# A change to a kernel

A Trainium2 kernel in Tile. Each change is traced through the code before it is run; then its result is given, and at the end why.

## The inputs

From the reference program:

~~~python
D_MODEL = 1024
BATCH = 1
SEQ = 512
DEPTH = 1
DEC_BATCH = 8
DEC_SEQ = 4
PAST_LEN = 1024
PAGE_SIZE = 128
HEAD_DIM = 64
NSA_HEADS = 8
NSA_KV_HEADS = 2
NSA_GROUP = NSA_HEADS // NSA_KV_HEADS
CMP_LEN = 32
CMP_STRIDE = 16
CMP_RATIO = CMP_LEN // CMP_STRIDE
CMP_HIDDEN = 64
SLC_BLOCK = 64
SLC_RATIO = SLC_BLOCK // CMP_STRIDE
N_SELECT = 16
WINDOW = 512
Q_BLOCK = 128
N_KV_SLOTS = 6
GLA_HEADS = 4
GLA_DK = 64
GLA_DV = 128
GLA_LOWRANK = 16
GLA_NORMALIZER = 16.0
GLA_CHUNK = 32
N_BUCKETS = 32
MAX_DISTANCE = 128
D_FF = ((8 * D_MODEL + 767) // 768) * 256
D_PLE = 256
EPS = 1e-6
NEG_INF = -1e30
FORCED_SCORE = 1e9
NSA_Q_DIM = NSA_HEADS * HEAD_DIM
NSA_KV_DIM = N_KV_SLOTS * NSA_KV_HEADS * HEAD_DIM
NSA_GATE_DIM = 3 * NSA_HEADS
GLA_QK_DIM = GLA_HEADS * GLA_DK
GLA_V_DIM = GLA_HEADS * GLA_DV
MIX_WIDTH = NSA_Q_DIM + GLA_V_DIM
IN_SPLITS = (NSA_Q_DIM, NSA_KV_DIM, NSA_GATE_DIM, GLA_QK_DIM, GLA_QK_DIM, GLA_V_DIM, GLA_LOWRANK, GLA_V_DIM)
IN_DIM = sum(IN_SPLITS)
~~~

The reference program's inputs, by name, type and shape:

~~~text
x_prompt: float32 [1, 512, 1024]
x_sample: float32 [8, 4, 1024]
cache_nsa_kv: float32 [1, 80, 128, 4, 2, 64]
cache_win_kv: float32 [1, 8, 512, 2, 2, 64]
state_gla: float32 [1, 8, 4, 64, 128]
page_table: int32 [8, 8]
p_prompt: float32 [1, 1, 512, 256]
p_sample: float32 [1, 8, 4, 256]
norm_mix: float32 [1, 1024]
w_in: float32 [1, 1024, 2856]
cmp_pe: float32 [1, 2, 32, 64]
cmp_w1: float32 [1, 2, 2048, 64]
cmp_w2: float32 [1, 2, 64, 64]
w_gk: float32 [1, 16, 256]
b_gk: float32 [1, 256]
gla_norm: float32 [1, 128]
w_o: float32 [1, 1024, 1024]
norm_ffn: float32 [1, 1024]
w_gate: float32 [1, 1024, 2816]
w_up: float32 [1, 1024, 2816]
w_down: float32 [1, 2816, 1024]
w_ple: float32 [1, 256, 1024]
norm_ple: float32 [1, 1024]
w_ple_gate: float32 [1, 1024, 1024]
rel_bias: float32 [32, 8]
norm_final: float32 [1024]
~~~

## The kernel

This version passes the check below. Parts that the changes do not touch are left out, as marked.

~~~python
from contextlib import ExitStack, nullcontext
import numpy as np
import concourse.bass as bass
import concourse.tile as tile
from concourse import mybir
from concourse._compat import with_exitstack
F32 = mybir.dt.float32
F32R = mybir.dt.float32r
I32 = mybir.dt.int32
AF = mybir.ActivationFunctionType
ALU = mybir.AluOpType
AX = mybir.AxisListType
D = 1024
SEQ = 512
NB = 8
NT = 4
NS = NB * NT
TT = SEQ + NS
PT, SC, NP = 2, 2, 6
HALF = ((0, 256), (256, TT))
KT = D // 128
NFF = 22
EPS = 1e-6
BIG = 1e30
FM_GLA = ("qg0", "qg1", "kg0", "kg1", "gg0", "gg1", "gg2", "gg3", "gl")
FM_NSA = ("kc", "vc", "ks", "kw", "q0", "q1", "q2", "q3")
FM = FM_GLA + FM_NSA
@with_exitstack
def kernel_body(ctx: ExitStack, tc: tile.TileContext, i: dict, o: dict):
    nc = tc.nc
    PE, ACT, DVE, POOL, SP = nc.tensor, nc.scalar, nc.vector, nc.gpsimd, nc.sync
    PSUM = bass.MemoryType.PSUM
    def pool(name, bufs=1, space=None, stack=ctx, side=None):
        kw = {"reuse_waits": "tile"}
        if space is not None:
            kw["space"] = space
        if side is not None:
            kw["side"] = side
        return stack.enter_context(tc.tile_pool(name=name, bufs=bufs, **kw))
    cst = pool("cst")
# ... lines 41 to 43 left out
    pe, sp = [None], [None]
    def mm(out, lhsT, rhs, start=True, stop=True):
        pe[0] = PE.matmul(out, lhsT, rhs, start=start, stop=stop)
    def proj_ps(name="pj"):
        return psp.tile([128, 512], F32, name=name, tag="pj")
    def load_x(t, hf):
        c0, c1 = HALF[hf]
        for k in range(0, KT, 4):
            SP.dma_start(t[:, k:k + 4, c0:c1], i["xT"][:, k:k + 4, c0:c1])
    def const(name, shape, dtype=F32, src=None):
        t = cst.tile(list(shape), dtype, name="c_" + name)
        SP.dma_start(t, i[name] if src is None else src)
        return t
    ones = cst.tile([128, 128], F32, name="ones")
    DVE.memset(ones, 1.0)
    mhalf = cst.tile([128, 4], F32, name="mhalf")
    DVE.memset(mhalf, -0.5)
    gcols = cst.tile([128, 4, KT], F32, name="gcols")
    pt = cst.tile([1, 64], I32, name="pt")
    ptb = cst.tile([128, 64], I32, name="ptb")
    pidx = cst.tile([128, 64], I32, name="pidx")
    issued = []
    def gather_page(dst, n, src):
        POOL.indirect_dma_start(out=dst, out_offset=None, in_=src.rearrange("a p c -> (a p) c"),
                                in_offset=bass.IndirectOffsetOnAxis(ap=pidx[:, n:n + 1], axis=0))
    def load_page(dst, n, src):
        def go():
            v = SP.value_load(pt[0:1, n:n + 1], min_val=0, max_val=src.shape[0] - 1)
            return SP.dma_start(dst, src[bass.ds(v, 1)].rearrange("a p c -> p (a c)"))
        if len(issued) < 4:
            issued.append(go())
        else:
            with tc.issue_after(issued[-4].ins):
                issued.append(go())
    third, count = [], [0, 0, 0]
    def fetch(src, n):
        own, b = (third[0], 1) if third and count[1] % 3 == 0 else (wp, 2)
        raw = own.tile([128, 1024], F32, name="wraw", bufs=b)
        count[1] += 1
        sp[0] = SP.dma_start(raw[:, :n], src)
        return raw
    def load_w(src, n, lo=None, dst=None, raw=None):
        raw = fetch(src, n) if raw is None else raw
        if dst is None:
            count[0] += 1
            own, b = (third[0], 1) if third and count[0] % 3 == 0 else (wp, 2)
            dst = [own.tile([128, 1024], F32R, name=name, bufs=b) for name in ("wh", "wl")]
        wh, wl = dst
        if lo is POOL:
            POOL.tensor_scalar(wh[:, :n], raw[:, :n], 1.0, 0.0, op0=ALU.mult, op1=ALU.add)
        else:
            ACT.copy(wh[:, :n], raw[:, :n])
        if lo is POOL:
            POOL.tensor_tensor(wl[:, :n], raw[:, :n], wh[:, :n], op=ALU.subtract)
        else:
            DVE.tensor_sub(wl[:, :n], raw[:, :n], wh[:, :n])
        return wh, wl
    def acc3(ps, n, w, wk, xh, xl, xk, hf, start, stop):
        c0, c1 = HALF[hf]
        wh, wl = w
        s = slice(wk * 128, (wk + 1) * 128)
        mm(ps[:, :n], wh[:, s], xh[:, xk, c0:c1], start=start, stop=False)
        mm(ps[:, :n], wh[:, s], xl[:, xk, c0:c1], start=False, stop=False)
        mm(ps[:, :n], wl[:, s], xh[:, xk, c0:c1], start=False, stop=stop)
    def proj(nk, xh, xl, hf, w):
        c0, c1 = HALF[hf]
        ps = proj_ps()
        for k in range(nk):
            acc3(ps, c1 - c0, w, k, xh, xl, k, hf, k == 0, k == nk - 1)
        return ps
    def sq_add(scr, acc, x, first):
        n = x.shape[-1]
        if first:
            ACT.activation(acc[:, :n], x, AF.Square)
        else:
            s = scr.tile([128, 288], F32, name="sq", bufs=2)
            ACT.activation(s[:, :n], x, AF.Square)
            DVE.tensor_add(acc[:, :n], acc[:, :n], s[:, :n])
    def rstd(scr, psn, accs, hf):
# ... lines 123 to 127 left out
        a = scr.tile([128, 4], F32, name="pst", bufs=2)
        r = scr.tile([128, 4], F32, name="prs", bufs=2)
        dg = scr.tile([128, 288], F32, name="ndg", bufs=2)
        for b, m, e in ((0, 128, 2), (2, 32, 3))[:hf + 1]:
            DVE.tensor_scalar(a[0:m, b:e], st[0:m, 2 * b:2 * e:2], 1.0 / D, EPS, op0=ALU.mult, op1=ALU.add)
            POOL.tensor_tensor(r[0:m, b:e], a[0:m, b:e], mhalf[0:m, b:e], op=ALU.pow)
            for z in range(b, e):
                DVE.tensor_scalar_mul(dg[0:m, 128 * z:128 * z + m], ident[0:m, 0:m], r[0:m, z:z + 1])
        return dg
    def bcast(psn, dg, hf):
        bc = psn("bc")
        mm(bc[:, 0:256], ones, dg[:, 0:256])
        if hf:
            mm(bc[:, 256:288], ones[0:32, :], dg[0:32, 256:288])
        return bc
    def norm_split(scr, h, bc, hf, g, xh, xl):
        c0, c1 = HALF[hf]
        n = c1 - c0
        r = scr.tile([128, 288], F32, name="nrs", bufs=2)
        ACT.copy(r[:, :n], bc[:, :n])
        for k in range(KT):
            t = scr.tile([128, 288], F32, name="xn", bufs=3)
            gk = gcols[:, g, k:k + 1]
            last = (POOL if k % 2 else DVE).tensor_tensor(t[:, :n], h[:, k, c0:c1], r[:, :n], op=ALU.mult)
            ACT.activation(xh[:, k, c0:c1], t[:, :n], AF.Copy, scale=gk)
            DVE.scalar_tensor_tensor(xl[:, k, c0:c1], t[:, :n], gk, xh[:, k, c0:c1], op0=ALU.mult, op1=ALU.subtract)
        return last, r
    nsa = ctx.enter_context(ExitStack())
    op_ = pool("op", stack=nsa)
    qF = op_.tile([128, NB, 32], F32, name="qF")
    POOL.memset(qF, 0.0)
    KTl = op_.tile([128, NB, 72], F32, name="KTl")
    VT = op_.tile([72, NB, 128], F32, name="VT")
    VCH = op_.tile([32, 2, 2, 64], F32R, name="VCH")
    GT = op_.tile([128, 4, 24], F32, name="GT")
    gate = [op_.tile([128, 4], F32, name=f"gate{z}") for z in range(2)]
    glr = op_.tile([64, TT], F32, name="glr")
    vnew = drp.tile([NS, 256], F32, name="vnew")
    biasd = drp.tile([128, 712], F32, name="biasd")
    lsd = drp.tile([128, 5, 256], F32, name="lsd")
    att_ = ctx.enter_context(ExitStack())
    ak = pool("ak", stack=att_)
    KD = [[ak.tile([128, 1056], F32R, name=f"KD{z}{g}") for g in range(2)] for z in range(2)]
    VHL = ak.tile([128, 4, 4, 2, 64], F32R, name="VHL")
    bia = ak.tile([128, 2496], F32, name="bia")
    band = bia[:, 0:2048].rearrange("p (h c) -> p h c", h=8)
    cb = bia[:, 2048:2496].rearrange("p (h c) -> p h c", h=8)
    rowv = ak.tile([128, 1], F32, name="rowv")
    psa = pool("psa", space=PSUM, stack=att_)
    def g1(name="g1"):
        return psa.tile([128, 512], F32, name=name, tag="sc", bufs=SC)
    xpool = ctx.enter_context(ExitStack())
    xp = pool("xp", stack=xpool, side="right")
    inp = ctx.enter_context(ExitStack())
    xh = xp.tile([128, KT, TT], F32R, name="xh")
    xl = xp.tile([128, KT, TT], F32R, name="xl")
    gx = pool("gx", stack=inp, side="right")
    xt = gx.tile([128, KT * TT], F32, name="x", tag="x")
    x = xt.rearrange("p (k t) -> p k t", k=KT)
    cpool = ctx.enter_context(ExitStack())
    cp = pool("cp", stack=cpool, side="right")
    first = ctx.enter_context(ExitStack())
    tp_ = pool("tp", stack=first)
    early = ctx.enter_context(ExitStack())
    np_ = pool("np", stack=early)
    SP.dma_start(gcols, i["gcols"])
    r_kc = fetch(i["win_fm"][FM.index("kc")], 1024)
    load_x(x, 0)
    load_x(x, 1)
    ident = const("ident", (128, 128))
    r_vc = fetch(i["win_fm"][FM.index("vc")], 1024)
    w_kc = load_w(None, 1024, raw=r_kc)
    xu = [np_.tile([128, KT, TT], F32R, name="xu" + z) for z in "hl"]
    for hf in range(2):
        c0, c1 = HALF[hf]
        for k in range(KT):
            gk, v = gcols[:, 0, k:k + 1], x[:, k, c0:c1]
            ACT.activation(xu[0][:, k, c0:c1], v, AF.Copy, scale=gk)
            DVE.scalar_tensor_tensor(xu[1][:, k, c0:c1], v, gk, xu[0][:, k, c0:c1], op0=ALU.mult, op1=ALU.subtract)
    w_vc = load_w(None, 1024, raw=r_vc)
    rb = []
    def input_norm(hf):
        c0, c1 = HALF[hf]
        n = c1 - c0
        sq = [np_.tile([128, 288], F32, name="sq", bufs=5) for _ in range(KT)]
        for k in range(KT):
            if k % 2:
                ACT.activation(sq[k][:, :n], x[:, k, c0:c1], AF.Square)
                DVE.tensor_add(sq[k][:, :n], sq[k - 1][:, :n], sq[k][:, :n])
            else:
                POOL.tensor_tensor(sq[k][:, :n], x[:, k, c0:c1], x[:, k, c0:c1], op=ALU.mult)
            if k % 4 == 3:
                DVE.tensor_add(sq[k][:, :n], sq[k - 2][:, :n], sq[k][:, :n])
        dg = rstd(np_, g1, sq[3::4], hf)
        return norm_split(np_, x, bcast(g1, dg, hf), hf, 0, xh, xl)
    def scaled(t, hf):
        c0, c1 = HALF[hf]
        DVE.tensor_mul(t[:, c0:c1], t[:, c0:c1], rb[hf][:, :c1 - c0])
    w1 = cp.tile([128, 2, 8, 128], F32, name="w1")
    SP.dma_start(w1, i["w1"])
    w2 = cp.tile([128, 64], F32, name="w2")
    SP.dma_start(w2, i["w2"])
    cpv = cp.tile([128, 2, 8, 66], F32, name="cpv")
    SP.dma_start(cpv[:, :, :, 64:66], i["pe"])
    hA = cp.tile([128, NB * 128 + 64], F32, name="hA")
    peb = cp.tile([128, 1], F32, name="peb")
    def page_block(b):
        pg = xc[:, 2048 * (b % 2):2048 * (b % 2) + 2048].rearrange("p (j c) -> p j c", j=8)
        with tc.issue_after(last.ins):
            for j in range(8):
                if j % 2:
                    load_page(pg[:, j, :], b * 8 + j, i["pgc"])
                else:
                    gather_page(pg[:, j, :], b * 8 + j, i["pgc"])
        return pg
    pages = []
    def block(b):
        pg = pages[b]
        for s in range(2):
            ps = g1("cps")
            with tc.issue_after(pe[0].ins):
                for k in range(8):
                    c = s * 128 + k * 16
                    mm(ps[:, :128], w1[:, s, k, :], pg[:, :, c:c + 16], start=k == 0, stop=k == 7)
            tmp = cp.tile([64, 2, 64], F32, name="ctmp", bufs=2)
            r0 = s * 64
            dst = hA[r0:r0 + 64, b * 128:b * 128 + 128].rearrange("p (g n) -> p g n", g=2)
            pv = ps[:, :128].rearrange("p (j g n) -> p g j n", j=8, g=2)
            ACT.copy(tmp.rearrange("p g (j n) -> p g j n", n=8), pv[64:128])
            ACT.copy(dst.rearrange("p g (j n) -> p g j n", n=8), pv[0:64])
            DVE.tensor_add(dst[:, :, 0:63], dst[:, :, 0:63], tmp[:, :, 1:64])
        if b + 2 < NB:
            pages.append(page_block(b + 2))
    def gelu2(ct, y, h):
        DVE.tensor_scalar_add(h, h, peb[:, 0:1])
        ACT.activation(ct, h, AF.Square)
        DVE.tensor_scalar(ct, ct, 0.044715, 1.0, op0=ALU.mult, op1=ALU.add)
        DVE.tensor_mul(ct, ct, h)
        ACT.activation(ct, ct, AF.Tanh, scale=float(np.sqrt(2.0 / np.pi)))
        DVE.scalar_tensor_tensor(y, ct, 1.0, h, op0=ALU.add, op1=ALU.mult)
    def compress_prompt():
        h = hA[:, 1024:1088]
        for s in range(2):
# ... lines 271 to 274 left out
            tmp = cp.tile([64, 66], F32, name="ptmp", bufs=2)
# ... lines 276 to 281 left out
        ct = cp.tile([128, 64], F32, name="ctp")
        y = cp.tile([128, 64], F32, name="yp")
# ... lines 284 to 298 left out
    def compress_pages():
        cty = gx.tile([128, KT * TT], F32, name="cty", tag="x")
# ... lines 301 to 312 left out
    DVE.memset(glr, 1.0)
    def fm_tile(name, evac, w=None, lo=None, then=None, xs=None):
        w = w or load_w(i["win_fm"][FM.index(name)], 1024, lo)
        for hf in range(2):
            c0, c1 = HALF[hf]
            evac(proj(KT, *(xs or (xh, xl)), hf, w), hf, c0, c1, c1 - c0)
            if then:
                then(hf)
    def tm_group(gi, evac, lo=None, then=None):
        w = [load_w(i["win_tm"][gi, kk], 1024, lo) for kk in range(2)]
        for t in range(5):
            c0 = 128 * t if t < 4 else TT - 128
            ps = proj_ps()
            for k in range(KT):
                wh, wl = w[k // 4]
                s = slice((k % 4) * 256, (k % 4) * 256 + 256)
                x0, x1 = xh[:, k, c0:c0 + 128], xl[:, k, c0:c0 + 128]
                mm(ps[:, :256], x0, wh[:, s], start=k == 0, stop=False)
                mm(ps[:, :256], x0, wl[:, s], start=False, stop=False)
                mm(ps[:, :256], x1, wh[:, s], start=False, stop=k == KT - 1)
            evac(ps, t)
            if then:
                then(t)
    def ev_c(s):
        raw = cp.tile([128, TT], F32, name="kraw", bufs=2)
        def then():
            for hf in range(2):
                scaled(raw, hf)
            ACT.dma_start(o["kv_fm"][s], raw)
            rv = raw[:, :SEQ].rearrange("p (n s t) -> p s n t", s=8, t=2)
            for g in range(2):
                for s2 in range(2):
                    DVE.tensor_copy(cpv[64 * s2:64 * s2 + 64, s, :, 32 * g:32 * g + 32],
                                    rv[64 * g:64 * g + 64, :, :, s2])
        def f(ps, hf, c0, c1, n):
            ACT.copy(raw[:, c0:c1], ps[:, :n])
        return f, then
    def ev_k(br, scale=None):
        raw = cp.tile([128, TT], F32, name="kraw", bufs=2)
        def f(ps, hf, c0, c1, n):
            ACT.copy(raw[:, c0:c1], ps[:, :n])
            src_, z0 = ps, 0
            if scale:
                scaled(raw, hf)
                src_, z0 = raw, c0
            a = 32 + 512 * br + 256 * hf
            for g in range(2):
                src = src_[64 * g:64 * g + 64, z0:z0 + 256]
                for q in range(2):
                    hv, lv = (KD[z][g][64 * q:64 * q + 64, a:a + 256] for z in range(2))
                    ACT.copy(hv, src)
                    DVE.tensor_sub(lv, src, hv)
            if hf:
                DVE.tensor_copy(KTl[:, :, 64 + 4 * br:68 + 4 * br],
                                src_[:, z0 + 256:z0 + 288].rearrange("p (b t) -> p b t", t=4))
                ACT.dma_start(o["kv_fm"][2 + br], raw)
        return f
    def ev_q(r):
        def f(ps, hf, c0, c1, n):
            for g in range(2):
                src = ps[64 * g:64 * g + 64, :256]
                hi = Q[g][64 * g:64 * g + 64, r, 256 * hf:256 * hf + 256]
                lo = Q[g][64 - 64 * g:128 - 64 * g, r, 256 * hf:256 * hf + 256]
                ACT.activation(hi, src, AF.Copy, scale=-0.125)
                DVE.scalar_tensor_tensor(lo, src, -0.125, hi, op0=ALU.mult, op1=ALU.subtract)
                if hf:
                    ACT.activation(qF[64 * g:64 * g + 64, :, 16 * g + 4 * r:16 * g + 4 * r + 4],
                                   ps[64 * g:64 * g + 64, 256:288].rearrange("p (b t) -> p b t", t=4),
                                   AF.Copy, scale=-0.125)
        return f
    def ev_v(ps, t):
        raw = cp.tile([128, 256], F32, name="vraw", bufs=2)
        if t < 4:
            ACT.copy(raw, ps[:, :256])
            ACT.dma_start(o["kv_tm"][128 * t:128 * t + 128], raw)
            pv = ps[:, :256].rearrange("p (a d) -> p a d", a=4)
            ACT.copy(VHL[:, t, :, 0, :], pv)
            DVE.tensor_sub(VHL[:, t, :, 1, :], pv, VHL[:, t, :, 0, :])
        else:
            ACT.copy(raw[0:32], ps[96:128, :256])
            ACT.dma_start(o["kv_tm"][SEQ:], raw[0:32])
            ACT.dma_start(vnew, raw[0:32])
            vv = vnew.rearrange("(b t) d -> t b d", t=4)
            for br in range(2):
                SP.dma_start(VT[64 + 4 * br:68 + 4 * br], vv[:, :, 128 * br:128 * br + 128])
    def ev_gl(ps, hf, c0, c1, n):
        ACT.copy(glr[32:48, c0:c1], ps[32:48, :n])
        ACT.activation(glr[0:24, c0:c1], ps[0:24, :n], AF.Tanh, scale=0.5)
    def gates():
        sel = cp.tile([24, 12], F32, name="sel")
        SP.dma_start(sel, i["sel"])
        ps = g1("gps")
        for q in range(4):
            PE.transpose(ps[:, 24 * q:24 * q + 24], glr[0:24, 128 * q:128 * q + 128], ident[0:24, 0:24])
        DVE.tensor_scalar(GT.rearrange("p a b -> p (a b)"), ps[:, 0:96], 0.5, 0.5, op0=ALU.mult, op1=ALU.add)
        sgS = cp.tile([24, NS], F32, name="sgS")
        DVE.tensor_scalar(sgS, glr[0:24, SEQ:], 0.5, 0.5, op0=ALU.mult, op1=ALU.add)
        for bg in range(2):
            gs = cp.tile([24, 4, 8, 4], F32, name="gs", bufs=2)
            DVE.tensor_mul(gs, sgS[:, 16 * bg:16 * bg + 16].rearrange("p (b t) -> p b t", t=4)[:, :, None, :].to_broadcast([24, 4, 8, 4]),
                           sel[:, 0:8][:, None, :, None].to_broadcast([24, 4, 8, 4]))
            ps = g1("gsp")
            mm(ps[:, 0:4], gs.rearrange("p b h t -> p (b h t)"), sel[:, 8:12])
            DVE.tensor_copy(gate[bg], ps[:, 0:4])
    def decays(dp):
        wgk = dp.tile([64, 256], F32, name="wgk")
        SP.dma_start(wgk[32:49, :], i["wgk"])
        ls = dp.tile([128, 5, 256], F32, name="ls")
        zm = dp.tile([128, 5, 256], F32, name="zm")
# ... lines 422 to 424 left out
            n = 128 if t < 4 else 32
            ps = g1("zps")
            mm(ps[:n, :256], glr[32:49, 128 * t:128 * t + n], wgk[32:49, :])
            ACT.activation(ls[:n, t, :], ps[:n, :256], AF.Abs)
            ACT.activation(ls[:n, t, :], ls[:n, t, :], AF.Exp, scale=-1.0)
            DVE.tensor_scalar(zm[:n, t, :], ps[:n, :256], 0.0, None, op0=ALU.min)
        ACT.activation(ls, ls, AF.Ln, bias=1.0)
        DVE.tensor_sub(ls, zm, ls)
        ACT.dma_start(lsd, ls)
    evs = [ev_c(z) for z in range(2)]
    fm_tile("kc", evs[0][0], w_kc, xs=xu)
    _, r = input_norm(0)
    rb.append(r)
    fm_tile("vc", evs[1][0], w_vc, xs=xu)
    last, r = input_norm(1)
    rb.append(r)
    for ev in evs:
        ev[1]()
    SP.dma_start(ptb, i["pt"].to_broadcast([128, 64]))
    SP.dma_start(pt, i["pt"])
    piota = const("piota", (128, 1))
    DVE.tensor_scalar(pidx, ptb, 128.0, piota[:, 0:1], op0=ALU.mult, op1=ALU.add)
    rel = tp_.tile([128, 8], F32, name="rel")
    r31 = tp_.tile([128, 8], F32, name="r31")
    for t in range(4):
        SP.dma_start(rel[32 * t:32 * t + 32], i["rel"])
    SP.dma_start(r31, i["rel"][31:32, :].to_broadcast([128, 8]))
    relm = tp_.tile([128, 2], F32, name="relm")
    SP.dma_start(relm, i["relm"])
    DVE.tensor_sub(rel, r31, rel)
    DVE.tensor_scalar(rel, rel, relm[:, 0:1], relm[:, 1:2], op0=ALU.mult, op1=ALU.add)
    dlt = tp_.tile([128, 4], F32, name="dlt")
    SP.dma_start(dlt, i["dlt"])
    ohp = tp_.tile([32, 1440], F32, name="ohp")
    SP.dma_start(ohp, i["ohp"])
    tab = tp_.tile([8, 1440], F32, name="tab")
    for z in range(3):
        ps = g1("tps")
        mm(ps[0:8, 0:480], rel[0:32, :], ohp[:, 480 * z:480 * z + 480])
        DVE.tensor_copy(tab[:, 480 * z:480 * z + 480], ps[0:8, 0:480])
    tabd = drp.tile([8, 1440], F32, name="tabd")
    SP.dma_start(tabd, tab)
    fm_tile("ks", ev_k(0, True), xs=xu)
    xc = gx.tile([128, KT * TT], F32, name="xc", tag="x")
    pages += [page_block(b) for b in range(2)]
    early.close()
    tp_ = pool("tq", stack=first)
    flip = tp_.tile([128, 128], F32, name="flip")
    SP.dma_start(flip, i["flip"])
    SP.dma_start(rowv, i["rowv"])
    rv = tp_.tile([128, 2496], F32, name="rv")
    SP.dma_start(rv[:, 0:2048].rearrange("p (h c) -> p h c", h=8),
                 bass.AP(tensor=tabd.tensor, offset=tabd.offset, ap=[[1, 128], [1440, 8], [1, 256]]))
    for pa in range(8):
        SP.dma_start(rv[16 * pa:16 * pa + 16, 2048:].rearrange("p (h c) -> p h c", h=8),
                     bass.AP(tensor=tabd.tensor, offset=tabd.offset + 384 + pa, ap=[[66, 16], [1440, 8], [1, 56]]))
    for z in range(5):
        ps = g1("fps")
        c0, c1 = 512 * z, min(512 * z + 512, 2496)
        mm(ps[:, :c1 - c0], flip, rv[:, c0:c1])
        ACT.copy(bia[:, c0:c1], ps[:, :c1 - c0])
    ohs = tp_.tile([128, 712], F32, name="ohs")
    SP.dma_start(ohs, i["ohs"])
    relS = tp_.tile([128, 4, 32], F32, name="relS")
    DVE.tensor_mul(relS[:, 0, :].rearrange("p (h t) -> p h t", t=4), rel[:, :, None].to_broadcast([128, 8, 4]),
                   dlt[:, None, :].to_broadcast([128, 8, 4]))
    DVE.tensor_copy(relS[:, 1:4, :], relS[:, 0:1, :].to_broadcast([128, 3, 32]))
    biasT = tp_.tile([128, 712], F32, name="biasT")
    for a, b in ((0, 512), (512, 712)):
        ps = g1("bps")
        mm(ps[:, 0:b - a], relS.rearrange("p a b -> p (a b)"), ohs[:, a:b])
        ACT.copy(biasT[:, a:b], ps[:, 0:b - a])
    SP.dma_start(biasd, biasT)
    block(0)
    compress_prompt()
    first.close()
    aq = pool("aq", stack=att_)
    Q = [aq.tile([128, 4, SEQ], F32R, name=f"Q{g}") for g in range(2)]
    fm_tile("kw", ev_k(1))
    block(1)
    block(2)
    fm_tile("gl", ev_gl)
    with ExitStack() as dcy:
        decays(pool("dp", stack=dcy))
    tm_group(0, ev_v, then=lambda t: block({1: 3, 3: 4}[t]) if t in (1, 3) else None)
    for r in range(3):
        fm_tile(f"q{r}", ev_q(r))
        block(5 + r)
    fm_tile("q3", ev_q(3))
    gates()
    compress_pages()
    cpool.close()
    gv = pool("gv", stack=inp, side="right")
    vg = gv.tile([128, 5, 512], F32, name="vg")
    gin = gx.tile([128, KT * TT], F32, name="gin", tag="x")
    qg = gin[:, 0:2 * TT].rearrange("p (a t) -> p a t", a=2)
    kg = gin[:, 2 * TT:4 * TT].rearrange("p (a t) -> p a t", a=2)
    om_n = gin[:, 4 * TT:].rearrange("p (a t) -> p a t", a=4)
    sq_ = pool("sq", stack=inp, side="right")
    pp_ = pool("pp", stack=att_, side="right")
    def ev_scaled(dst, idx, scale):
        def f(ps, hf, c0, c1, n):
            ACT.activation(dst[:, idx, c0:c1], ps[:, :n], AF.Copy, scale=scale)
        return f
    def ev_vg(gi):
        def f(ps, t):
            cs = slice((gi - 1) * 256, gi * 256)
            if t < 4:
                ACT.copy(vg[:, t, cs], ps[:, :256])
            else:
                ACT.copy(vg[0:32, 4, cs], ps[96:128, :256])
        return f
    def ttr(out, in0, in1, init, acc):
        DVE.tensor_tensor_reduce(out=out, in0=in0, in1=in1, scale=1.0, scalar=init, op0=ALU.add, op1=ALU.min, accum_out=acc)
    def unit(qb, g):
        n1 = 128 * (qb + 1)
        nn = min(256, n1)
        nf = n1 - nn
        mn = pp_.tile([128, 4, 8], F32, name="mnp", bufs=2)
        sm = pp_.tile([128, 4, 3, 2], F32, name="smp", bufs=2)
        sc = pp_.tile([128, 4, 3], F32, name="scp", bufs=2)
        POOL.memset(sm, 0.0)
        Ps = []
        def qk(ps, r, a, n):
            for z in range(2):
                mm(ps, Q[g][:, r, 128 * qb:128 * qb + 128], KD[z][g][:, a:a + n], start=z == 0, stop=z == 1)
        for r in range(4):
            P = pp_.tile([128, 544], F32, name="Pp", bufs=NP)
            P1 = P[:, 32 + n1:32 + 2 * n1] if qb < 2 else pp_.tile([128, 512], F32, name="Pq", bufs=5)[:, 0:n1]
            Ps.append((P, (P[:, 32:32 + n1], P1)))
        def first(r, C):
            ttr(Ps[r][0][:, 0:32], C, cb[:, 4 * g + r, 24 - 8 * qb:56 - 8 * qb], 3e38, mn[:, r, 0:1])
        if qb == 3:
            Z = g1("sc")
            for r in range(4):
                qk(Z[:, 32 * r:32 * r + 32], r, 0, 32)
            for r in range(4):
                first(r, Z[:, 32 * r:32 * r + 32])
        for r in range(4):
            hd = 4 * g + r
            P, Pv = Ps[r]
            X = g1("sc")
            if qb == 0:
                qk(X[:, 0:32], r, 0, 32)
                for z in range(2):
                    mm(X[:, 32:288], Q[g][:, r, 0:128], KD[z][g][:, 32:].rearrange("p (b c) -> p b c", b=2)[:, :, 0:128],
                       start=z == 0, stop=z == 1)
                first(r, X[:, 0:32])
                S2 = X[:, 32:160], X[:, 160:288]
            else:
                Y = g1("sc")
# ... lines 576 to 578 left out
                else:
                    qk(X[:, :32 + n1], r, 0, 32 + n1)
                    first(r, X[:, 0:32])
                    S2 = X[:, 32:32 + n1], Y[:, :n1]
                qk(Y[:, :n1], r, 544, n1)
# ... lines 584 to 589 left out
            for b in range(2):
# ... lines 591 to 593 left out
                ACT.activation(Pv[b][:, nf:], Pv[b][:, nf:], AF.Exp, bias=m[:, 1 + b:2 + b], scale=-1.0,
                               accum_out=sm[:, r, 1 + b, 1:2])
        DVE.tensor_reduce(sc, sm, axis=AX.X, op=ALU.add)
        DVE.reciprocal(sc, sc)
        DVE.tensor_mul(sc, sc, GT[:, qb, :].rearrange("p (b h r) -> p h r b", b=3, h=2)[:, g])
        if qb == 0:
            DVE.tensor_scalar_mul(sc[:, :, 0], sc[:, :, 0], rowv[:, 0:1])
        for r in range(4):
            P = Ps[r][0]
# ... lines 603 to 607 left out
        O = psa.tile([128, 512], F32, name="pO", tag="pO", bufs=1)
        blocks = [(None, None)] + [(kt, b) for b in range(2) for kt in range(qb + 1)]
        for z, (kt, b) in enumerate(blocks):
            tp = psa.tile([128, 512], F32, name="pT", tag="pT", bufs=PT)
            w = 32 if kt is None else 128
            for r in range(4):
                P, Pv = Ps[r]
                PE.transpose(tp[0:w, 128 * r:128 * r + 128],
                             P[:, 0:32] if kt is None else Pv[b][:, 128 * kt:128 * kt + 128], ident)
            ph = pp_.tile([128, 512], F32R, name="ph", bufs=3)
            pl = pp_.tile([128, 512], F32R, name="pl", bufs=3)
            ACT.copy(ph[0:w], tp[0:w])
            DVE.tensor_sub(pl[0:w], tp[0:w], ph[0:w])
            if kt is None:
                vst = VCH[:, g, :, :].rearrange("p a d -> p (a d)")
            else:
                vst = VHL[:, kt, 2 * b + g, :, :].rearrange("p a d -> p (a d)")
            mm(O, vst, ph[0:w], start=z == 0, stop=False)
            mm(O, vst, pl[0:w], start=False, stop=z == len(blocks) - 1)
            if z % 4 == 2:
                tick()
        tmp = pp_.tile([128, 512], F32, name="pOt", bufs=1)
# ... lines 630 to 633 left out
    biasS = pp_.tile([128, 712], F32, name="biasS")
    SP.dma_start(biasS, biasd)
    Gm = pp_.tile([128, 128], F32, name="Gm")
    SP.dma_start(Gm, i["Gm"])
    kc = pp_.tile([128, 14], F32, name="kc")
    SP.dma_start(kc, i["kc"])
    SG = []
    def ss(name):
        return psa.tile([128, 512], F32, name=name, tag="ss", bufs=1)
    def s_head(bg):
        P = sq_.tile([128, 1608], F32, name="Ps", bufs=2)
        mn = sq_.tile([128, 8], F32, name="mns", bufs=2)
        sm = sq_.tile([128, 16], F32, name="sms", bufs=2)
        ps = ss("stail")
        for b4 in range(4):
            mm(ps[32 * b4:32 * b4 + 32, 0:72], qF[:, 4 * bg + b4, :], KTl[:, 4 * bg + b4, :])
        DVE.tensor_tensor_reduce(out=P[:, 1536:1600], in0=ps[:, 0:64], in1=biasS[:, 640:704], scale=1.0, scalar=3e38,
                                 op0=ALU.add, op1=ALU.min, accum_out=mn[:, 0:1])
        DVE.tensor_add(P[:, 1600:1608], ps[:, 64:72], biasS[:, 704:712])
        DVE.tensor_reduce(mn[:, 1:3], P[:, 1600:1608].rearrange("p (b t) -> p b t", b=2), axis=AX.X, op=ALU.min)
# ... lines 654 to 657 left out
        ps = ss("simp")
        mm(ps[:, 0:64], Gm, pc)
        imp = pp_.tile([128, 64], F32, name="imp", bufs=2)
        ACT.copy(imp, ps[:, 0:64])
        im = imp.rearrange("p (k n) -> p k n", n=4)
        sl = sq_.tile([128, 4, 16], F32, name="sl", bufs=2)
        DVE.tensor_reduce(sl[:, 0, :], im[:, :, 0:3], axis=AX.X, op=ALU.add)
        DVE.scalar_tensor_tensor(sl[:, 1, 1:15], sl[:, 0, 1:15], 2.0, im[:, 1:15, 3], op0=ALU.mult, op1=ALU.add)
        DVE.tensor_add(sl[:, 1, 1:15], sl[:, 1, 1:15], im[:, 0:14, 3])
        DVE.tensor_reduce(mn[:, 5:6], sl[:, 1, 1:15], axis=AX.X, op=ALU.min)
# ... lines 668 to 673 left out
    def s_chunk(bg, c):
        P, pc, pen, mn, sm = SG[bg]
        ps = ss("sS")
        for b4 in range(4):
            b = 4 * bg + b4
            kt = pp_.tile([128, 512], F32, name="kch", bufs=2)
# ... lines 680 to 688 left out
        if c == 0:
            DVE.tensor_tensor_reduce(out=P[:, 0:512].rearrange("p (k c) -> p k c", c=64),
                                     in0=ps.rearrange("p (k c) -> p k c", c=64),
                                     in1=pen[:, 0:8, None].to_broadcast([128, 8, 64]), scale=1.0,
                                     scalar=mn[:, 1:2], op0=ALU.add, op1=ALU.min, accum_out=mn[:, 3:4])
        elif c == 1:
            DVE.tensor_add(P[:, 896:1024], ps[:, 384:512], biasS[:, 0:128])
            DVE.tensor_tensor_reduce(out=P[:, 512:896].rearrange("p (k c) -> p k c", c=64),
                                     in0=ps[:, 0:384].rearrange("p (k c) -> p k c", c=64),
                                     in1=pen[:, 8:14, None].to_broadcast([128, 6, 64]), scale=1.0,
                                     scalar=mn[:, 3:4], op0=ALU.add, op1=ALU.min, accum_out=mn[:, 7:8])
            pv = P[:, 896:1024].rearrange("p (k c) -> p k c", c=64)
            DVE.tensor_tensor_reduce(out=pv, in0=pv, in1=pen[:, 14:16, None].to_broadcast([128, 2, 64]), scale=1.0,
                                     scalar=mn[:, 7:8], op0=ALU.add, op1=ALU.min, accum_out=mn[:, 4:5])
        else:
            DVE.tensor_tensor_reduce(out=P[:, 1024:1536], in0=ps, in1=biasS[:, 128:640], scale=1.0,
                                     scalar=mn[:, 2:3], op0=ALU.add, op1=ALU.min, accum_out=mn[:, 5:6])
    def s_weights(bg):
        P, pc, pen, mn, sm = SG[bg]
        pieces = ((0, 1024, 1), (1024, 1536, 2), (1600, 1604, 1), (1604, 1608, 2))
        for z, (a, b, br) in enumerate(pieces):
            ACT.activation(P[:, a:b], P[:, a:b], AF.Exp, bias=mn[:, 3 + br:4 + br], scale=-1.0, accum_out=sm[:, 2 + z:3 + z])
        DVE.tensor_add(sm[:, 8:10], sm[:, 2:4], sm[:, 4:6])
        DVE.reciprocal(sm[:, 10:12], sm[:, 8:10])
        DVE.tensor_mul(sm[:, 12:14], sm[:, 10:12], gate[bg][:, 1:3])
        DVE.tensor_scalar_mul(pc, pc, gate[bg][:, 0:1])
        for a, b, br in pieces:
            DVE.tensor_scalar_mul(P[:, a:b], P[:, a:b], sm[:, 11 + br:12 + br])
    def s_scores():
        for bg in range(2):
            s_head(bg)
            for c in range(3):
                yield from s_chunk(bg, c)
            s_weights(bg)
    scores = s_scores()
    def tick(*_):
        next(scores, None)
    tick()
    unit(3, 0)
    fm_tile("kg0", ev_scaled(kg, 0, 1.0), lo=POOL, then=tick)
    unit(3, 1)
    unit(0, 0)
    unit(0, 1)
    fm_tile("kg1", ev_scaled(kg, 1, 1.0), lo=POOL, then=tick)
    unit(2, 0)
    fm_tile("qg0", ev_scaled(qg, 0, 0.125), lo=POOL, then=tick)
    tm_group(1, ev_vg(1), lo=POOL, then=tick)
    tick()
    unit(1, 0)
    fm_tile("qg1", ev_scaled(qg, 1, 0.125), lo=POOL, then=tick)
    unit(2, 1)
    unit(1, 1)
    tm_group(2, ev_vg(2), lo=POOL, then=tick)
    tick()
    for _ in scores:
        pass
    att_.close()
    psu = pool("psu", space=PSUM)
    psg = pool("psg", space=PSUM, stack=inp)
    def g1(name="g1"):
        return psg.tile([128, 512], F32, name=name, tag="g1", bufs=2)
    gz = pool("gz", stack=inp, side="right")
    om_g = gz.tile([128, 4, TT], F32, name="om_g")
    sp_ = pool("sp", stack=inp, side="right")
    gp = pool("gp", stack=nsa)
    def ev_silu(idx):
        def f(ps, hf, c0, c1, n):
            t = gz.tile([128, 288], F32, name="sth", bufs=2)
            ACT.activation(t[:, :n], ps[:, :n], AF.Tanh, scale=0.5)
            DVE.scalar_tensor_tensor(om_g[:, idx, c0:c1], t[:, :n], 1.0, ps[:, :n], op0=ALU.add, op1=ALU.mult)
        return f
    def s_values():
        for bg in range(2):
            P = SG[bg][0]
            O = psg.tile([128, 512], F32, name="sO", tag="sO", bufs=1)
            for kg_ in range(4):
                n = min(4, 13 - 4 * kg_)
                tp = proj_ps("sT")
                pT = sp_.tile([128, 512], F32, name="pT", bufs=2)
                for j in range(n):
                    kt = 4 * kg_ + j
                    w = 128 if kt < 12 else 72
                    PE.transpose(tp[0:w, 128 * j:128 * j + 128], P[:, 128 * kt:128 * kt + w], ident)
                if n == 4:
                    (ACT.copy if kg_ % 2 else DVE.tensor_copy)(pT, tp)
                else:
                    DVE.tensor_copy(pT[0:72, 0:128], tp[0:72, 0:128])
                for j in range(n):
                    kt = 4 * kg_ + j
                    w = 128
                    if kt < 8:
                        vt = sp_.tile([128, 4, 128], F32, name="vch", bufs=4)
# ... lines 781 to 786 left out
                    elif kt < 12:
                        vt = sp_.tile([128, 4, 128], F32, name="vch", bufs=4)
# ... lines 789 to 796 left out
            Os = sp_.tile([128, 128], F32, name="Os", bufs=2)
            ACT.copy(Os, O[:, 0:128])
            tp = g1("sOT")
            PE.transpose(tp[:, 0:128], Os, ident)
            for g in range(2):
                DVE.tensor_copy(om_n[64 * g:64 * g + 64, :, SEQ + 16 * bg:SEQ + 16 * bg + 16].rearrange("p r (b t) -> p b r t", t=4),
                                tp[64 * g:64 * g + 64, 0:128].rearrange("p (b h r t) -> p b h r t", b=4, h=2, r=4)[:, :, g])
    values = s_values()
    def tick(*_):
        next(values, None)
    tri = gp.tile([128, 3, 128], F32, name="tri")
    SP.dma_start(tri, i["tri"])
    tri4 = gp.tile([32, 3, 32], F32, name="tri4")
    SP.dma_start(tri4, i["tri4"])
    bmask = gp.tile([128, 8], F32, name="bmask")
    SP.dma_start(bmask, i["bmask"])
    glan = gp.tile([128, 1], F32, name="glan")
    SP.dma_start(glan, i["glan"])
    glah = gp.tile([128, 1], F32, name="glah")
    DVE.tensor_scalar_mul(glah, glan, 0.5)
    ls = gp.tile([128, 5, 256], F32, name="ls")
    SP.dma_start(ls, lsd)
    qs = gp.tile([128, 2, NS], F32, name="qs")
    qm = gp.tile([128, 2, 36 * NB], F32, name="qm")
    ksm = gp.tile([128, 2, NS], F32, name="ksm")
    kds = gp.tile([128, 2, NS], F32, name="kds")
    Es = gp.tile([128, 2, NS], F32, name="Es")
    POOL.memset(qm, 0.0)
    for ip in range(2):
# ... lines 826 to 829 left out
        Ens = gp.tile([128, 2, NS], F32, name="Ens", bufs=1)
# ... lines 831 to 838 left out
    atm = gp.tile([32, 4, 32], F32, name="atm")
    for hh in range(2):
# ... lines 841 to 844 left out
        DVE.tensor_mul(atm[:, hh::2, :], attps[0:32, 0:64].rearrange("p (h c) -> p h c", h=2),
                       tri4[:, 2:3, :].to_broadcast([32, 2, 32]))
    kdTp = g1("kdTp")
    kdT = gp.tile([32, 4, 64], F32, name="kdT")
# ... lines 849 to 851 left out
    vs3 = gp.tile([96, 512], F32R, name="vs3")
    kd3 = gp.tile([96, 4, 128], F32R, name="kd3")
# ... lines 854 to 863 left out
    oi = gp.tile([128, 128], F32, name="oi")
    ois = gp.tile([128, 128], F32, name="ois")
    oiq = psg.tile([128, 512], F32, name="oiq", tag="go", bufs=1)
    for ip in range(2):
        s01 = gp.tile([128, 17, 128], F32, name="s01", tag="S", bufs=2)
# ... lines 869 to 875 left out
        for z in range(2):
            U = psu.tile([128, 512], F32, name="U", tag="U", bufs=2)
            for hh in range(2):
                hd = 2 * ip + hh
                vb = gp.tile([96, 4, 128], F32R, name="vb", tag="atts", bufs=2)
                DVE.tensor_tensor(vb, vs3[:, hd * 128:hd * 128 + 128][:, None, :].to_broadcast([96, 4, 128]),
                                   bmask[0:96, 4 * z:4 * z + 4][:, :, None].to_broadcast([96, 4, 128]), op=ALU.mult)
                mm(U, kd3[:, hd, :], vb.rearrange("p b d -> p (b d)"), start=hh == 0, stop=hh == 1)
            for b in range(4 * z, 4 * z + 4):
                DVE.scalar_tensor_tensor(s1[:, b, :], s0[:, b, :], Es[:, ip, 4 * b + 3:4 * b + 4],
                                         U[:, (b % 4) * 128:(b % 4) * 128 + 128], op0=ALU.mult, op1=ALU.add)
        SP.dma_start(o["st_s"][:, ip], s1)
        tick()
# ... lines 889 to 893 left out
    sst = gp.tile([128, 4], F32, name="sst")
    ACT.activation(ois, oi, AF.Square, accum_out=sst[:, 0:1])
    DVE.tensor_scalar(sst[:, 1:2], sst[:, 0:1], 1.0 / 128, EPS, op0=ALU.mult, op1=ALU.add)
    POOL.tensor_tensor(sst[:, 2:3], sst[:, 1:2], mhalf[:, 0:1], op=ALU.pow)
    DVE.tensor_scalar_mul(oi, oi, sst[:, 2:3])
    oit = g1("oit")
    PE.transpose(oit[:, 0:128], oi, ident)
    og_s = gp.tile([128, 128], F32, name="og_s")
    ACT.activation(og_s, oit[:, 0:128], AF.Copy, scale=glah[:, 0:1])
    def split_o(k, hf):
        c0, c1 = HALF[hf]
        src = om_n[:, k, c0:c1] if k < 4 else om_g[:, k - 4, c0:c1]
        ACT.copy(xh2[:, k, c0:c1], src)
        DVE.tensor_sub(xl2[:, k, c0:c1], src, xh2[:, k, c0:c1])
    kdz = gp.tile([128, 4, 4, 128], F32, name="kdz")
    POOL.memset(kdz, 0.0)
    for ip in range(2):
# ... lines 911 to 914 left out
        E = gp.tile([128, SEQ], F32, name="E", bufs=2)
        En = gp.tile([128, SEQ], F32, name="En", bufs=2)
        X = gp.tile([128, SEQ], F32, name="X", bufs=2)
        ACT.activation(E, bps, AF.Exp)
        ACT.activation(En, bps, AF.Exp, scale=-1.0)
# ... lines 920 to 924 left out
        qe = gp.tile([128, SEQ], F32, name="qe", bufs=2)
# ... lines 926 to 929 left out
        S = gp.tile([128, 17, 128], F32, name="S", bufs=2)
# ... lines 931 to 936 left out
        for t in range(4):
            U = psu.tile([128, 512], F32, name="U", tag="U", bufs=2)
# ... lines 939 to 943 left out
            for c in range(4 * t, 4 * t + 4):
                DVE.scalar_tensor_tensor(S[:, c + 1, :], S[:, c, :], E[:, 32 * c + 31:32 * c + 32],
                                         U[:, (c % 4) * 128:(c % 4) * 128 + 128], op0=ALU.mult, op1=ALU.add)
            tick()
        for j in range(2):
            fm_tile(f"gg{2 * ip + j}", ev_silu(2 * ip + j), lo=POOL, then=tick)
        if ip:
            xh2 = xp.tile([128, KT, TT], F32R, name="xh2", tag="xh")
            xl2 = xp.tile([128, KT, TT], F32R, name="xl2", tag="xl")
            raw_o = [fetch(i["wo"][mt], 1024) for mt in range(2)]
        atts, ops = [], []
        for hh in range(2):
# ... lines 956 to 960 left out
            att = gp.tile([128, 4, 128], F32, name="atts", bufs=2)
            DVE.tensor_mul(att, attp.rearrange("p (t c) -> p t c", t=4),
                           tri[:, 2:3, :].to_broadcast([128, 4, 128]))
            atts.append(att)
        tick()
        if ip:
            w_wo = [load_w(None, 1024, raw=raw) for raw in raw_o]
            for k in range(6):
                split_o(k, 0)
        for hh in range(2):
# ... lines 971 to 973 left out
            op = psu.tile([128, 512], F32, name="U", tag="U", bufs=2) if hh else psg.tile([128, 512], F32, name="go", tag="go", bufs=1)
# ... lines 975 to 981 left out
        if ip:
            part = psu.tile([128, 512], F32, name="pk", tag="U", bufs=2)
            for k in range(6):
                acc3(part, HALF[0][1], w_wo[0], k, xh2, xl2, k, 0, k == 0, False)
        for hh in range(2):
            hd = 2 * ip + hh
            op = ops[hh]
            og = gp.tile([128, 4, 128], F32, name="og", bufs=2)
            so = gp.tile([128, 4, 128], F32, name="so", bufs=1)
            st = gp.tile([128, 12], F32, name="gst", bufs=2)
# ... lines 992 to 1014 left out
    h = hp_.tile([128, KT, TT], F32, name="h")
    xh = hp_.tile([128, KT, TT], F32R, name="xh3", tag="xh")
    xl = hp_.tile([128, KT, TT], F32R, name="xl3", tag="xl")
# ... lines 1018 to 1023 left out
    def pk(name="pk"):
        count[2] += 1
        own, tag = (psu, "U") if count[2] % 2 else (psf, "pk")
        return own.tile([128, 512], F32, name=name, tag=tag, bufs=2)
    def nm(name):
        return psf.tile([128, 512], F32, name=name, tag="nm", bufs=2)
    def residual(mt, hf, ps, acc):
        c0, c1 = HALF[hf]
        n = c1 - c0
        DVE.tensor_add(h[:, mt, c0:c1], h[:, mt, c0:c1], ps[:, :n])
        sq_add(fp, acc[hf], h[:, mt, c0:c1], mt == 0)
    def new_acc():
        return [fp.tile([128, 288], F32, name="acc2", bufs=4) for _ in range(2)]
    def stats(hf):
        return rstd(fp, nm, [acc[hf]], hf)
    def norm(dg, hf, g):
        norm_split(fp, h, bcast(nm, dg, hf), hf, g, xh, xl)
    def resident(src, n, mt, tag):
        dst = [wr.tile([128, n], F32R, name=f"{tag}{z}{mt}") for z in "hl"]
        return load_w(src, n, POOL if mt % 2 else None, dst)
    acc = new_acc()
    w = w_wo
    own = {z: wr.tile([128, 1024], F32R, name="wo" + z)
# ... lines 1047 to 1051 left out
    for hf in range(2):
# ... lines 1053 to 1066 left out
    hh = hd_.tile([128, NFF, TT], F32R, name="hh")
    hl = hd_.tile([128, NFF, TT], F32R, name="hl")
    for mt in range(NFF):
# ... lines 1070 to 1078 left out
        for hf in range(2):
# ... lines 1080 to 1088 left out
            t = fp.tile([128, 288], F32, name="ft", bufs=2)
            t2 = fp.tile([128, 288], F32, name="ft2", bufs=2)
# ... lines 1091 to 1099 left out
        def down(z, w, hf):
            c0, c1 = HALF[hf]
            for k in range(cuts[z], cuts[z + 1]):
                acc3(pss[hf], c1 - c0, w, k - cuts[z], hh, hl, k, hf, k == 0, k == NFF - 1)
        def load_down(z):
            return load_w(i["wd"][mt][:, 128 * cuts[z]:128 * cuts[z + 1]], 128 * (cuts[z + 1] - cuts[z]))
# ... lines 1106 to 1124 left out
    wple = [wr.tile([128, 2, 1024], F32R, name=f"wple{z}") for z in "hl"]
# ... lines 1126 to 1130 left out
    pr = pl_.tile([128, 2, TT], F32, name="pr")
    SP.dma_start(pr, i["pT"])
    prh = pl_.tile([128, 2, TT], F32R, name="prh")
    prl = pl_.tile([128, 2, TT], F32R, name="prl")
# ... lines 1135 to 1138 left out
    def finish(dg, hf):
        c0, c1 = HALF[hf]
        n = c1 - c0
        bc = bcast(nm, dg, hf)
        r = fp.tile([128, 288], F32, name="nrs", bufs=2)
        ACT.copy(r[:, :n], bc[:, :n])
        for k in range(0, KT, 2):
            y = pl_.tile([128, 2, 288], F32, name="y", bufs=4)
# ... lines 1147 to 1154 left out
    for hf in (1, 0):
        c0, c1 = HALF[hf]
        n = c1 - c0
        for mt in range(KT):
# ... lines 1159 to 1164 left out
            t = fp.tile([128, 288], F32, name="ft", bufs=2)
# ... lines 1166 to 1176 left out
        sq = fp.tile([128, 288], F32, name="sq", bufs=2)
# ... lines 1178 to 1180 left out
_INS = ("xT", "pT", "gcols", "pt", "ident", "win_fm", "win_tm", "wo", "wg", "wu", "wd", "wpg", "wple",
        "w1", "pe", "w2", "pgc", "pgk", "pgv", "wink", "winv", "s0", "wgk", "glan", "rel",
        "tri", "tri4", "bmask", "relm", "dlt", "piota", "rowv", "Gm", "kc", "ohp", "ohs", "sel", "flip")
_OUTS = {"yT": (128, 8, TT), "kv_fm": (4, 128, TT), "kv_tm": (TT, 256), "wk": (8, 128, 512), "wv": (2, 4, 128, 4, 128),
         "st_p": (4, 64, 128), "st_s": (128, 2, 8, 128)}
def _bucket(n):
    n = np.maximum(n, 0)
    nf = np.maximum(n, 1).astype(np.float32)
    large = 16 + (np.log(nf / np.float32(16)) / np.float32(np.log(8.0)) * 16).astype(np.int32)
    return np.where(n < 16, n, np.minimum(large, 31))
def _onehot(dist, masked):
    idx = np.where(masked, 31, np.where(_bucket(dist) == 31, -1, _bucket(dist)))
    return (idx[..., None, :] == np.arange(32)[:, None]).astype(np.float32)
# ... lines 1194 to 1225 left out
def _tiles(w):
    k, m = w.shape
    return w.reshape(k // 128, 128, m // 128, 128).transpose(2, 1, 0, 3).reshape(m // 128, 128, k)
# ... lines 1229 to 1246 left out
    d["win_fm"] = _tiles(np.concatenate(cols, 1))
# ... lines 1248 to 1285 left out
def _program():
    import concourse.bacc as _bacc
    nc = _bacc.Bacc("TRN2", target_bir_lowering=False, num_devices=1)
    return nc
def kernel(**inputs):
    from concourse.bass_utils import run_bass_kernel_spmd as _run
    nc = _program()
    arrays = _layout({k: np.asarray(v) for k, v in inputs.items()})
    ins = {k: nc.dram_tensor("in_" + k, a.shape, mybir.dt.from_np(a.dtype), kind="ExternalInput").ap()
           for k, a in arrays.items()}
    outs = {k: nc.dram_tensor("out_" + k, s, F32, kind="ExternalOutput").ap() for k, s in _OUTS.items()}
    with tile.TileContext(nc) as tc:
        kernel_body(tc, ins, outs)
    r = _run(nc, [{"in_" + k: a for k, a in arrays.items()}], core_ids=[0])
    return _returned({k: r.results[0]["out_" + k] for k in _OUTS})
~~~

## The check

Each version is built for the chip and then run in the instruction-level simulator with its race detector on. The run must end, and the outputs must be finite and agree with the reference within bounds. A version can fail by a data race, a semaphore race, a deadlock, NaN or inf, wrong values, a read of memory that it has not written, or a refusal by the build. The simulator fills memory that was never written with NaN and refuses most reads of bytes that still belong to an earlier tile. Tile gives a tile its slot at its first write; tiles of one tag take their slots in the order in which the code first writes them, while other ready work may be reordered; a deadlock over slots is found when the kernel is built.

## Change 1, to the kernel above

~~~diff
--- before.py
+++ after.py
@@ -187,7 +187,6 @@
     cpool = ctx.enter_context(ExitStack())
     cp = pool("cp", stack=cpool, side="right")
     first = ctx.enter_context(ExitStack())
-    tp_ = pool("tp", stack=first)
     early = ctx.enter_context(ExitStack())
     np_ = pool("np", stack=early)
     SP.dma_start(gcols, i["gcols"])
@@ -197,6 +196,10 @@
     ident = const("ident", (128, 128))
     r_vc = fetch(i["win_fm"][FM.index("vc")], 1024)
     w_kc = load_w(None, 1024, raw=r_kc)
+    SP.dma_start(ptb, i["pt"].to_broadcast([128, 64]))
+    SP.dma_start(pt, i["pt"])
+    piota = const("piota", (128, 1))
+    DVE.tensor_scalar(pidx, ptb, 128.0, piota[:, 0:1], op0=ALU.mult, op1=ALU.add)
     xu = [np_.tile([128, KT, TT], F32R, name="xu" + z) for z in "hl"]
     for hf in range(2):
         c0, c1 = HALF[hf]
@@ -334,7 +337,7 @@
             if then:
                 then(t)
     def ev_c(s):
-        raw = cp.tile([128, TT], F32, name="kraw", bufs=2)
+        raw = cp.tile([128, TT], F32, name="kraw", bufs=3)
         def then():
             for hf in range(2):
                 scaled(raw, hf)
@@ -347,14 +350,9 @@
         def f(ps, hf, c0, c1, n):
             ACT.copy(raw[:, c0:c1], ps[:, :n])
         return f, then
-    def ev_k(br, scale=None):
-        raw = cp.tile([128, TT], F32, name="kraw", bufs=2)
-        def f(ps, hf, c0, c1, n):
-            ACT.copy(raw[:, c0:c1], ps[:, :n])
-            src_, z0 = ps, 0
-            if scale:
-                scaled(raw, hf)
-                src_, z0 = raw, c0
+    def ev_k(br, late=False):
+        raw = cp.tile([128, TT], F32, name="kraw", bufs=3)
+        def split(src_, z0, hf):
             a = 32 + 512 * br + 256 * hf
             for g in range(2):
                 src = src_[64 * g:64 * g + 64, z0:z0 + 256]
@@ -366,7 +364,15 @@
                 DVE.tensor_copy(KTl[:, :, 64 + 4 * br:68 + 4 * br],
                                 src_[:, z0 + 256:z0 + 288].rearrange("p (b t) -> p b t", t=4))
                 ACT.dma_start(o["kv_fm"][2 + br], raw)
-        return f
+        def then():
+            for hf in range(2):
+                scaled(raw, hf)
+                split(raw, HALF[hf][0], hf)
+        def f(ps, hf, c0, c1, n):
+            ACT.copy(raw[:, c0:c1], ps[:, :n])
+            if not late:
+                split(ps, 0, hf)
+        return f, then
     def ev_q(r):
         def f(ps, hf, c0, c1, n):
             for g in range(2):
@@ -431,19 +437,21 @@
         ACT.activation(ls, ls, AF.Ln, bias=1.0)
         DVE.tensor_sub(ls, zm, ls)
         ACT.dma_start(lsd, ls)
-    evs = [ev_c(z) for z in range(2)]
+    evs = [ev_c(0), ev_c(1), ev_k(0, True)]
     fm_tile("kc", evs[0][0], w_kc, xs=xu)
+    w_ks = load_w(i["win_fm"][FM.index("ks")], 1024)
     _, r = input_norm(0)
     rb.append(r)
     fm_tile("vc", evs[1][0], w_vc, xs=xu)
+    fm_tile("ks", evs[2][0], w_ks, xs=xu)
     last, r = input_norm(1)
     rb.append(r)
     for ev in evs:
         ev[1]()
-    SP.dma_start(ptb, i["pt"].to_broadcast([128, 64]))
-    SP.dma_start(pt, i["pt"])
-    piota = const("piota", (128, 1))
-    DVE.tensor_scalar(pidx, ptb, 128.0, piota[:, 0:1], op0=ALU.mult, op1=ALU.add)
+    xc = gx.tile([128, KT * TT], F32, name="xc", tag="x")
+    pages += [page_block(b) for b in range(2)]
+    early.close()
+    tp_ = pool("tp", stack=first)
     rel = tp_.tile([128, 8], F32, name="rel")
     r31 = tp_.tile([128, 8], F32, name="r31")
     for t in range(4):
@@ -457,6 +465,8 @@
     SP.dma_start(dlt, i["dlt"])
     ohp = tp_.tile([32, 1440], F32, name="ohp")
     SP.dma_start(ohp, i["ohp"])
+    ohs = tp_.tile([128, 712], F32, name="ohs")
+    SP.dma_start(ohs, i["ohs"])
     tab = tp_.tile([8, 1440], F32, name="tab")
     for z in range(3):
         ps = g1("tps")
@@ -464,11 +474,6 @@
         DVE.tensor_copy(tab[:, 480 * z:480 * z + 480], ps[0:8, 0:480])
     tabd = drp.tile([8, 1440], F32, name="tabd")
     SP.dma_start(tabd, tab)
-    fm_tile("ks", ev_k(0, True), xs=xu)
-    xc = gx.tile([128, KT * TT], F32, name="xc", tag="x")
-    pages += [page_block(b) for b in range(2)]
-    early.close()
-    tp_ = pool("tq", stack=first)
     flip = tp_.tile([128, 128], F32, name="flip")
     SP.dma_start(flip, i["flip"])
     SP.dma_start(rowv, i["rowv"])
@@ -500,7 +505,7 @@
     first.close()
     aq = pool("aq", stack=att_)
     Q = [aq.tile([128, 4, SEQ], F32R, name=f"Q{g}") for g in range(2)]
-    fm_tile("kw", ev_k(1))
+    fm_tile("kw", ev_k(1)[0])
     block(1)
     block(2)
     fm_tile("gl", ev_gl)
~~~

### Trace

1. The diff, hunk by hunk.
 - Pool `tp` is no longer opened before `np`.
 - The `ptb`, `pt`, `piota`, `pidx` lines move up, to just after `w_kc = load_w(...)`.
 - `kraw` in `ev_c` goes from 2 to 3 buffers in pool `cp`.
 - `ev_k` takes `late`, its `kraw` also has 3 buffers, the splitting goes into `split`, and it returns `f, then`.
 - `evs` gains `ev_k(0, True)`. `w_ks` is loaded after `kc`, the `ks` projection runs before `input_norm(1)`, and `xc`, `page_block(0..1)`, `early.close()` and the opening of `tp` move ahead of `rel`.
 - A load of `ohs` is inserted after `ohp`.
 - The old `ks`, `xc`, `pages`, `early.close()` and `tq` lines go.
 - `kw` uses `ev_k(1)[0]`.

2. Pool order. Left-side pools opened were `tp` then `np`, later `tq`. Now `np` is opened, closed by `early.close()`, and then `tp_ = pool("tp", stack=first)` opens on the bytes that `np` had. Is a tile taken from `tp_` before that? The first use is `rel = tp_.tile(...)`, after the new opening. `input_norm`, `rstd` and the `xu` tiles use `np_` and are all traced before `early.close()`. `first.close()` follows `compress_prompt()` as it did, and nothing else sits on the left in between.

3. Space. In the early phase `tp` held `ohp` 5760, `tab` 5760 and about 90 bytes beside `np`; those 11.6 KB are gone, while `kraw` adds 544*4 = 2176 bytes. `np` holds at least two `xu` tiles of 17408 plus five `sq` of 1152, three `xn`, two `nrs` and two `ndg`, about 48.6 KB. The new `tp` holds 5760 + 5760 + `flip` 512 + `rv` 9984 + `ohs` 2848 + `relS` 512 + `biasT` 2848, about 28.3 KB, below `np`. Then `aq` with two tiles of 8192 and `dp` with about 11.3 KB are also below it. The peak of the old version fell in the early phase and it shrinks; no refusal over space appears.

4. Moved index code. `pidx` reads `ptb` and `piota[:, 0:1]`: `SP.dma_start(ptb, ...)` and `const("piota", (128, 1))` stand just ahead of it, and all live in `cst`, opened at the start. `pt` is filled before any `SP.value_load(pt...)`. Tile tracks the DMA completions, so the read follows the landing.

5. Weight slots. Fetch order stays `kc`, `vc`, `ks`. `wraw` has two buffers: `kc` slot 0, `vc` slot 1, `ks` slot 0. Who frees slot 0? The ACT copy and DVE subtract in `w_kc = load_w(None, 1024, raw=r_kc)`, traced earlier. `wh`/`wl` also have two buffers: `w_kc`, `w_vc`, then `w_ks` over `w_kc`. The readers of `w_kc` are the matmuls of `fm_tile("kc", ...)`, which stand before `w_ks = load_w(...)`. So ACT and DVE wait for PE at that point. Does PE need a later ACT or DVE instruction for `kc`? It needs `xu`, `w_kc` and evacuations by `ACT.copy(raw...)`, all earlier. No slot cycle.
 `third` is empty as far as the printed lines to this point show, so the counters pick `wp`.

6. `kraw` by hand. Slots: `kc` 0, `vc` 1, `ks` 2, first written in that order by the ACT evacuations; `ev_k(1)` is the fourth and takes slot 0. Slot 0's last readers are `ACT.dma_start(o["kv_fm"][s], raw)` and the `cpv` copies, in the `for ev in evs` loop, long before `kw`. With two buffers the third would have waited on `then` of the first, which needs `rb[1]`; the third buffer removes that. Both tile calls say `bufs=3`, so the tag is consistent.

7. The late path. For hf = 0, `f` writes raw 0:256; for hf = 1, raw 256:544. `then` runs after both `rb.append(r)`: hf 0 scales 0:256 by `rb[0]`, and `split(raw, 0, 0)` writes `KD` columns 32:288. hf 1 scales 256:544, `split(raw, 256, 1)` writes columns 288:544, copies raw 512:544 into `KTl[..., 64:68]` and sends `raw` to `kv_fm[2]`, now entirely scaled. These are the values of the old scaled path.
 `rb` is an `nrs` tile pair with two buffers in `np`: r0 and r1 take one each, and `then` precedes `early.close()`. The unit column scale per token commutes with the projection, as before.

8. The quadrant hazard. `DVE.tensor_sub(lv, src, hv)` now has `src` in raw at partition 64g and `hv` at 64q, both in SBUF; for g != q they start in different quadrants. The Trainium skill says such an instruction can hang together with a later exposed Vector instruction. The old `ks` path had the same operands (`src_ = raw`); what closes it is that Tile makes the later Vector instructions that could hang with it wait, and no critical section surrounds this code.

9. The non-late path. `ev_k(1)[0]` is `f` alone; `f` copies raw and calls `split(ps, 0, hf)`: source `ps[64g:, 0:256]`, then `ps[:, 256:288]` and the DMA at hf 1, when both raw halves exist. Omitting `then` omits only scaling, which `kw` does not need because it projects `xh, xl`.

10. `xc` and pages. `xc` shares tag "x" with `xt`; the last readers of x are the squares and `norm_split` of `input_norm(1)`, traced above. `last` is the Pool product at k = 7, and it exists before `page_block`. The gathers are ordered after it on Pool. The SP page loads wait for x's release and may hold up the later `rel` loads on SP; do x's readers wait for any later SP transfer? Their inputs `x`, `gcols`, `ident` and weights were all issued before. So there is at most delay and no cycle. Blocks 0 and 1 write disjoint halves 0:2048 and 2048:4096 of xc's 4352 columns. `block(0)` reads the first half later with `w1` and refills it through Tile's tracked dependences.

11. `rel` and its companions now overlay `np` bytes. Their DMA writes must wait for the readers of the `np` bytes they take, such as the `xu` reads by `ks`; with `reuse_waits` at "tile" Tile's waits cover that, and all those readers come earlier.

12. `ohs`. The inserted pair precedes `tab`, while the original `ohs = tp_.tile([128, 712]...)` and its load after the `fps` loop are not removed by any hunk. So two tiles of one name share one buffer. Could the second block for ever? The first tile's only accessor is its own DMA; its release depends on that completion alone, and the second DMA then writes the same contents. The matmul `bps` reads the second tile. The cost is one wasted transfer.

13. PSUM. `ks` uses `proj_ps()` and each tile is freed by one ACT copy; `bcast` and `rstd` take "sc" tiles as before. No group is left open across them: each half ends with its stop at k = 7.

14. Weighing. `rstd`, `compress_prompt` and the opening of `psp`, `wp` and `drp` are partly or wholly left out, but the change does not alter their operands. The riskiest new accesses are the third `kraw` held until `rb[1]`, closed by `bufs=3`, and the doubled `ohs`, closed by the first tile having only its DMA to release it. No fault is found, so the version is expected to pass.

Verdict before the run: it passes the check (chance of passing: 90 in 100).

### Result

The version passed the check.

## Why change 1 passed

A near version read memory that it had not written, or went out of bounds:

~~~text
RuntimeError: Attempt to read data for sbuf tensor pt_71 (id: 9) accessed memory that's uninitialized
~~~

From that version to this one:

~~~diff
--- before.py
+++ after.py
@@ -197,4 +197,8 @@
     r_vc = fetch(i["win_fm"][FM.index("vc")], 1024)
     w_kc = load_w(None, 1024, raw=r_kc)
+    SP.dma_start(ptb, i["pt"].to_broadcast([128, 64]))
+    SP.dma_start(pt, i["pt"])
+    piota = const("piota", (128, 1))
+    DVE.tensor_scalar(pidx, ptb, 128.0, piota[:, 0:1], op0=ALU.mult, op1=ALU.add)
     xu = [np_.tile([128, KT, TT], F32R, name="xu" + z) for z in "hl"]
     for hf in range(2):
@@ -449,8 +453,4 @@
     early.close()
     tp_ = pool("tp", stack=first)
-    SP.dma_start(ptb, i["pt"].to_broadcast([128, 64]))
-    SP.dma_start(pt, i["pt"])
-    piota = const("piota", (128, 1))
-    DVE.tensor_scalar(pidx, ptb, 128.0, piota[:, 0:1], op0=ALU.mult, op1=ALU.add)
     rel = tp_.tile([128, 8], F32, name="rel")
     r31 = tp_.tile([128, 8], F32, name="r31")
~~~

The change moves `pages += [page_block(b) for b in range(2)]` up to just after the `for ev in evs` loop. That is the spot where the old code filled the page table, so the filling lines must now stand earlier than that. `page_block` is traced at once. For odd j, `load_page` runs `SP.value_load(pt[0:1, n:n + 1], ...)`; for even j, `gather_page` reads `pidx[:, n:n + 1]`.

Both have contents because `SP.dma_start(pt, i["pt"])`, `SP.dma_start(ptb, ...)`, `piota` and the `DVE.tensor_scalar(pidx, ...)` now stand after `w_kc = load_w(None, 1024, raw=r_kc)`. Tile makes a reader wait for writers already traced; a writer traced later gives the read nothing to wait for.

The near version left those four lines after `early.close()` and `tp_ = pool("tp", stack=first)`, hence after the page blocks. Its message names `pt_71` as uninitialized, which fits the `value_load` on SP. The likely first reader is page 1, block 0's first odd j. Its `pidx` gathers had the same defect, though the message does not name them. The rule comes from the code's order and the message.

On a chip. No chip run of this version is shown, and a pass in the simulator leaves that open.

The trace in hindsight. Step 4 decided it: it finds `ptb`, `piota` and `pt` written ahead of `pidx` and any `value_load`, which is the very order the near run lacked. Step 14 instead ranks the third `kraw` and the doubled `ohs` as the riskiest, without naming the table.

Step 3's remark that the old peak fell in the early phase cannot be checked, because tiles of later phases are left out. The recounts agree: `kraw` 544*4 = 2176 bytes, `np` 2*17408 + 12*1152 = 48640, the new `tp` 28312 including the small tiles, `xc` 8*544 = 4352 columns, and `ohs` is indeed made twice.

The run settles that the two `ohs` tiles and the three `kraw` slots build without deadlock. It does not settle the quadrant question of step 8, since nothing shown says that the simulator models that hang. The trace names `rstd`, `compress_prompt` and the pools `psp`, `wp`, `drp` as left out.

To carry over. When a call that reads a table through `value_load` or an index column is moved earlier in Tile code, check that the DMAs and the computation that fill the table are traced before its new place.
